# A change to a kernel

A Trainium2 kernel in raw Bass. Each change is traced through the code before it is run; then its result is given, and at the end why.

## The inputs

From the reference program:

~~~python
D_MODEL = 1024
BATCH = 1
SEQ = 256
DEPTH = 2
GRID_W = 64
HEAD_DIM = 64
EPS = 1e-6
ROPE_THETA = 10000.0
Q_BLOCK = 128
NEG_INF = -1e30
NA_HEADS = 4
NA_WIN_ROWS = 8
NA_WIN_COLS = 16
GQA_Q_HEADS = 6
GQA_KV_HEADS = 2
DIL_GROUPS = ((128, 1), (512, 4), (2048, 16))
DIL_HEADS_PER_GROUP = 2
DIL_HEADS = len(DIL_GROUPS) * DIL_HEADS_PER_GROUP
QA_W = NA_HEADS * HEAD_DIM
QB_W = GQA_Q_HEADS * HEAD_DIM
QC_W = DIL_HEADS * HEAD_DIM
KA_W = NA_HEADS * HEAD_DIM
KB_W = GQA_KV_HEADS * HEAD_DIM
KC_W = DIL_HEADS * HEAD_DIM
Q_W = QA_W + QB_W + QC_W
KV_W = KA_W + KB_W + KC_W
N_BRANCHES = 3
GATE_W = N_BRANCHES * D_MODEL
IN_W = Q_W + 2 * KV_W + GATE_W
BR_A = NA_HEADS * HEAD_DIM
BR_B = GQA_Q_HEADS * HEAD_DIM
BR_C = DIL_HEADS_PER_GROUP * HEAD_DIM
BRANCH_W = BR_A + BR_B + BR_C
FFN_DIM = 2816
N_EXPERTS = 8
TOP_K = 2
EXPERT_DIM = 3584
kernel_name = 'hybrid_gated_mixer_encoder'
_drawn_inputs = setup_inputs
def setup_inputs(seed: int = 0) -> dict:
    key = jax.random.key(seed)
    ks = jax.random.split(key, 12)
    n_dense = (DEPTH + 1) // 2
    n_moe = DEPTH // 2
    f32 = jnp.float32
    nrm = jax.random.normal
    x = nrm(ks[0], (BATCH, SEQ, D_MODEL), f32)
    norm_gains = 1.0 + 0.1 * nrm(ks[1], (DEPTH, 2, D_MODEL), f32)
    w_in = nrm(ks[2], (DEPTH, D_MODEL, IN_W), f32) * D_MODEL ** -0.5
    qk_gains = 1.0 + 0.1 * nrm(ks[3], (DEPTH, 3, 2, HEAD_DIM), f32)
    na_rpb = 0.1 * nrm(ks[4], (DEPTH, NA_HEADS, 2 * NA_WIN_ROWS - 1, 2 * NA_WIN_COLS - 1), f32)
    branch_scale = jnp.concatenate([
        jnp.full((BR_A,), BR_A ** -0.5, f32),
        jnp.full((BR_B,), BR_B ** -0.5, f32),
        jnp.full((BR_C,), BR_C ** -0.5, f32)])
    w_branch = nrm(ks[5], (DEPTH, BRANCH_W, D_MODEL), f32) * branch_scale[None, :, None]
    w_out = nrm(ks[6], (DEPTH, D_MODEL, D_MODEL), f32) * D_MODEL ** -0.5
    ffn_w_gu = nrm(ks[7], (n_dense, D_MODEL, 2 * FFN_DIM), f32) * D_MODEL ** -0.5
    ffn_w_down = nrm(ks[8], (n_dense, FFN_DIM, D_MODEL), f32) * FFN_DIM ** -0.5
    moe_router = nrm(ks[9], (n_moe, D_MODEL, N_EXPERTS), f32) * D_MODEL ** -0.5
    moe_w_gu = nrm(ks[10], (n_moe, N_EXPERTS, D_MODEL, 2 * EXPERT_DIM), f32) * D_MODEL ** -0.5
    moe_w_down = nrm(ks[11], (n_moe, N_EXPERTS, EXPERT_DIM, D_MODEL), f32) * EXPERT_DIM ** -0.5
    return {'x': x, 'norm_gains': norm_gains, 'w_in': w_in, 'qk_gains': qk_gains,
            'na_rpb': na_rpb, 'w_branch': w_branch, 'w_out': w_out,
            'ffn_w_gu': ffn_w_gu, 'ffn_w_down': ffn_w_down, 'moe_router': moe_router,
            'moe_w_gu': moe_w_gu, 'moe_w_down': moe_w_down}
def setup_inputs(seed=0):
    import zlib
    import numpy as np
    out = dict(_drawn_inputs(seed))
    spreads = {}
    factors = {}
    for name, (base, spread) in spreads.items():
        noise = np.random.default_rng([zlib.crc32(name.encode()), seed]).standard_normal(out[name].shape)
        drawn = base * np.exp(spread * noise) if base else spread * noise
        out[name] = __import__('jax').numpy.asarray(drawn.astype(out[name].dtype))
    for name, factor in factors.items():
        out[name] = (out[name] * factor).astype(out[name].dtype)
    return out
~~~

## The kernel

This version passes the check below. Parts that the changes do not touch are left out, as marked.

~~~python
from contextlib import ExitStack
import numpy as np
import concourse.bass as bass
from concourse import mybir
F32 = mybir.dt.float32
F32R = mybir.dt.float32r
I32 = mybir.dt.int32
ALU = mybir.AluOpType
ACT = mybir.ActivationFunctionType
AX_X = mybir.AxisListType.X
P = 128
SEQ, D_MODEL, DEPTH = 256, 1024, 2
BLOCKS = SEQ // P
DC = D_MODEL // P
# ... lines 15 to 18 left out
SCALE = HEAD ** -0.5
# ... lines 20 to 37 left out
EXPERTS, EXPERT_DIM = 8, 3584
SLOTS = 96
# ... lines 40 to 51 left out
TOKENS = 32
TOKEN_GROUPS = SLOTS // TOKENS
# ... lines 54 to 57 left out
STREAMS = 4
PARTS = 2
Y_STREAM = D_MODEL // STREAMS
STREAM = (COLS, EXPERT_DIM // STREAMS - COLS)
ACT_COL = (0, STREAM[0])
CHUNKS = [STREAMS * width // P for width in STREAM]
# ... lines 64 to 77 stand in the diff
C_ROPE = C_COLM + GRID_W
C_ZERO = C_ROPE + 2 * 2 * BLOCKS * HEAD
C_END = C_ZERO + D_MODEL
ROWS = SLOTS
NO_ROW = EXPERTS * ROWS
NO_Y = NO_ROW - ROWS
def softmax_units():
    v0 = 0
# ... lines 86 to 102 left out
DUOS = [(v, g) for v in range(NV) for g in range(len(UNITS[2 * v][0]))]
# ... lines 104 to 118 left out
    for layer in range(DEPTH):
        tiles += [("qkv", layer, n) for n in range(QKV_TILES)]
        tiles += [("gate", layer, n) for n in range(GATE_TILES)]
# ... lines 122 to 137 left out
DOWN = down_tiles()
# ... lines 139 to 142 left out
    for part in range(PARTS):
        for kind in "gu":
# ... lines 145 to 153 left out
def build(nc, x_in, norm_gains, w_in, qk_gains, na_rpb, w_branch, w_out, ffn_w_gu, ffn_w_down,
# ... lines 155 to 165 left out
    with ExitStack() as ctx:
        def sb(name, cols, dt=F32, scope=ctx):
            return scope.enter_context(nc.sbuf_tensor(name, [P, cols], dt))
# ... lines 169 to 172 left out
        def sem(name):
            return ctx.enter_context(nc.semaphore(name))
        bank = [ctx.enter_context(nc.psum_tensor(f"bank{i}", [P, 512], F32)) for i in range(8)]
# ... lines 176 to 178 left out
        (b_raw, b_hi), (b2_raw, b_lo) = sb_split("b", DC * SEQ), sb_split("b2", DC * SEQ)
        x_sb = sb("x_sb", BLOCKS * D_MODEL)
        h_sb = sb("h_sb", BLOCKS * D_MODEL)
        cst = sb("cst", C_BAND)
        qk_gain = sb("qk_gain", 6 * HEAD)
# ... lines 184 to 190 stand in the diff
        head_ss = sb("head_ss", BLOCKS * QK_HEADS)
        head_rstd = sb("head_rstd", BLOCKS * QK_HEADS)
        neg_max = sb("neg_max", NU * BLOCKS)
        exp_sum = sb("exp_sum", NU * BLOCKS)
# ... lines 195 to 214 left out
        late = sb("late", D_MODEL)
# ... lines 216 to 227 left out
        hT = [pair(a_hi, a_lo, DC * SEQ, SEQ), pair(b_hi, b_lo, DC * SEQ, SEQ)]
# ... lines 229 to 232 left out
        pickedT = a_raw[:, D_MODEL:D_MODEL + DC * SLOTS].rearrange("p (c t) -> p c t", t=SLOTS)
# ... lines 234 to 246 left out
        rope_a, rope_b = prob_area, probT_rope[:, 0:6 * SEQ]
        probT = probT_rope[:, 0:8 * SEQ].rearrange("p (s e c t) -> p s e c t", s=2, e=2, c=2)
# ... lines 249 to 255 stand in the diff
        esum = exp_sum[:, :].rearrange("p (u b) -> p u b", b=BLOCKS)
        rsum = exp_rsum[:, :].rearrange("p (u b) -> p u b", b=BLOCKS)
        ident = cst[:, C_IDENT:C_IDENT + P]
# ... lines 259 to 265 stand in the diff
        mod16 = attn_cst[:, C_MOD16 - C_BAND:C_COLM - C_BAND]
        colmask = attn_cst[:, C_COLM - C_BAND:C_ROPE - C_BAND]
        rope_cs = attn_cst[:, C_ROPE - C_BAND:C_ZERO - C_BAND].rearrange("p (r s b d) -> p r s b d", r=2, s=2, b=BLOCKS)
        ffn_act = [score_area[:, i * 512:(i + 1) * 512] for i in range(2)]
        at = [TOKEN_GROUPS * STREAM[0]]
# ... lines 271 to 283 stand in the diff
        row_at = rows_f[:, two * EXPERTS:(two + BLOCKS) * EXPERTS].rearrange("p (b e) -> p b e", b=BLOCKS)
        row_f = rows_f[:, (two + BLOCKS) * EXPERTS:]
        pairs = sorting[:, 0:EXPERTS * EXPERTS].rearrange("p (a b) -> p a b", b=EXPERTS)
        count, key, order, lowest, highest, position, cap, margin, is_last = [
# ... lines 288 to 291 left out
            "p (k b) -> p k b", k=2)
# ... lines 293 to 300 stand in the diff
        lo_ready = sem("lo_ready")
        w_used = sem("w_used")
        gainT_done, gainT_ready = sem("gainT_done"), sem("gainT_ready")
        sumsq_done, rstd_ready = sem("sumsq_done"), sem("rstd_ready")
        h_ready, xT_done = sem("h_ready"), sem("xT_done")
        hT_hi_ready, hT_ready = sem("hT_hi_ready"), sem("hT_ready")
# ... lines 307 to 318 left out
        sigmoid_done, y_done, y_read = sem("sigmoid_done"), sem("y_done"), sem("y_read")
# ... lines 320 to 330 stand in the diff
        rows_zeroed, ranks_ready, dispatched, picked_loaded = (
            sem("rows_zeroed"), sem("ranks_ready"), sem("dispatched"), sem("picked_loaded"))
# ... lines 333 to 336 left out
        dve_step = sem("dve_step")
        pool_step = sem("pool_step")
        expert_rank = sem("expert_rank")
# ... lines 340 to 419 left out
        def passes(eng, first_picks, body, next_round=None):
# ... lines 421 to 430 left out
            if OVER:
                eng.wait_ge(most_ready, 1)
                count = eng.value_load(most[0:1, 0:1], min_val=0, max_val=2 * SEQ)
# ... lines 434 to 439 left out
        def _(sp):
# ... lines 441 to 475 left out
            def load_tile(j, e):
# ... lines 477 to 484 left out
                part, first, n = DOWN[t]
# ... lines 486 to 535 left out
            if OVER:
                sp.wait_ge(most_ready, 1)
                count = sp.value_load(most[0:1, 0:1], min_val=0, max_val=2 * SEQ)
# ... lines 539 to 546 left out
        def _(pool):
            steps = [0]
            def own(ins):
                steps[0] += 1
                ins.then_inc(pool_step, 1)
                pool.wait_ge(pool_step, steps[0])
# ... lines 553 to 566 left out
            def norm_power(k):
                for b in range(BLOCKS):
# ... lines 569 to 571 left out
                    nc.gpsimd.tensor_tensor(rstd[:, b:b + 1], first, neg_half[:, 0:1], ALU.pow).then_inc(rstd_ready, 1)
            def head_power(layer, n):
# ... lines 574 to 577 left out
                half = neg_half[:, 0:BLOCKS * (hi - lo)].rearrange("p (b h) -> p b h", b=BLOCKS)
                nc.gpsimd.tensor_tensor(hr[:, :, lo:hi], v, half, ALU.pow).then_inc(head_rstd_ready, 1)
# ... lines 580 to 602 left out
            def bias_mask(layer):
                pool.wait_ge(bias_loaded, 16 * BLOCKS * 2 * NA_HEADS * (layer + 1))
                v = bias_sb[:, :].rearrange("p (n c) -> p n c", c=GRID_W)
                nc.gpsimd.tensor_tensor(v, v, colmask.unsqueeze(1).broadcast_to([P, v.shape[1], GRID_W]),
                                        ALU.add).then_inc(bias_ready, 1)
            for layer in range(DEPTH):
# ... lines 609 to 617 left out
                if layer + 1 < DEPTH:
                    pool.wait_ge(score_masked, MASKED * (layer + 1))
                    load_bias(layer + 1)
                norm_power(2 * layer + 1)
# ... lines 622 to 631 stand in the diff
            own(nc.gpsimd.tensor_scalar(row_at, position.unsqueeze(1).broadcast_to([P, BLOCKS, EXPERTS]),
                                        float(ROWS), None, ALU.mult))
            own(nc.gpsimd.tensor_tensor(row_at, row_at, ranks, ALU.add))
            own(nc.gpsimd.tensor_tensor(rank, ranks, cap.unsqueeze(1).broadcast_to([P, BLOCKS, EXPERTS]), ALU.subtract))
# ... lines 636 to 647 left out
            pool.wait_ge(h_scaled, BLOCKS)
# ... lines 649 to 654 left out
            pool.wait_ge(y_stored, Y_ZEROED + 16 * STREAMS * (EXPERTS - 1))
# ... lines 656 to 659 left out
        def _(act):
            gains_by_layer = qk_gains.rearrange("l a b d -> l (a b d)")
            split = Splitter(act, "hi")
            def norm_squares(k):
                for b in range(BLOCKS):
                    if k == 0:
                        act.wait_ge(x_loaded[b], 16)
                    for half in range(2):
                        if k:
                            act.wait_ge(x_ready, 4 * (k - 1) + 2 * b + half + 1)
                            act.wait_ge(rstd_ready, BLOCKS * k)
                        cols = slice(half * 512, (half + 1) * 512)
                        nc.scalar.activation(h[:, b, cols], x[:, b, cols], ACT.Square, scale=D_MODEL ** -0.5,
                                             accum_out=sumsq[:, 2 * b + half:2 * b + half + 1]).then_inc(sumsq_done, 1)
            def hT_hi(k):
                for c in range(DC):
                    if c < 4:
                        act.wait_ge(xT_done, 4 * k + c + 1)
                    else:
                        act.wait_ge(hT_ready, DC * k + c - 3)
# ... lines 680 to 708 left out
                last_tile = used(layer, "gate", p)
# ... lines 710 to 713 left out
            def exponents(layer, u):
                v, e = divmod(u, 2)
                act.wait_ge(max_ready, NU * layer + u + 1)
                for b in range(BLOCKS):
                    if UNITS[u][3] == "B":
                        src, scale = score_bank(DUOS.index((v, 0)), e)[:, b * SEQ:(b + 1) * SEQ], SCALE
                    else:
                        src, scale = soft(u)[:, b, :], 1.0
# ... lines 722 to 748 left out
            for layer in range(DEPTH):
# ... lines 750 to 798 left out
                split.dense(used(layer, "out", OUT_TILES - 1))
# ... lines 800 to 809 stand in the diff
                        gate_tile = used(layer // 2, "g", s)
                        split.dense(gate_tile + 2)
# ... lines 812 to 817 left out
                        if layer == 0 and s == 6:
                            act.dma_start(picked_rows[NO_ROW:NO_ROW + P, :], constants[:, C_ZERO:C_END]).then_inc(rows_zeroed, 16)
# ... lines 820 to 826 left out
                            act.wait_ge(ffn_act_ready, s - 1)
# ... lines 828 to 843 stand in the diff
                for part in range(PARTS):
                    act.wait_ge(w_used, moe_used(item, MOE_PLACE[("g", part, DC - 1)]))
                    for b in range(groups):
                        nc.scalar.activation(act_cols(b, part), bank[b][:, 0:STREAM[part]], ACT.Silu).then_inc(silu_done, 1)
# ... lines 848 to 850 left out
                if first:
                    act.wait_ge(y_stored, item * 16 * STREAMS + Y_ZEROED)
                for b in order:
# ... lines 854 to 858 left out
                    if not (first and more):
                        nc.scalar.copy(y_hi[:, cols], y_place(b)).then_inc(y_hi_ready, 1)
                    elif b == order[0]:
                        nc.scalar.copy(y_raw[:, cols], y_place(b)).then_inc(last_y_copied, 1)
                    elif b == order[1]:
                        nc.scalar.copy(y_raw[:, cols], y_place(b)).then_inc(y_copied, TOKEN_GROUPS + 1 - groups)
            passes(act, first_picks, expert)
        @block.vector
        def _(dve):
            steps = [0]
            def own(ins):
                steps[0] += 1
                ins.then_inc(dve_step, 1)
                dve.wait_ge(dve_step, steps[0])
            def norm_apply(k):
                for b in range(BLOCKS):
                    dve.wait_ge(rstd_ready, BLOCKS * k + b + 1)
# ... lines 876 to 879 left out
                if k == 0:
                    dve.wait_ge(gainT_done, 1)
                    nc.vector.tensor_copy(gainT[:, :], bank[0][:, 0:2 * DEPTH * DC]).then_inc(gainT_ready, 1)
                    dve.wait_ge(gainT_ready, 1)
                    split.dense(1)
                for c in range(DC):
# ... lines 886 to 889 left out
                    last.then_inc(hT_ready, 1)
# ... lines 891 to 991 left out
            def merge(layer, m):
# ... lines 993 to 998 left out
                if m >= 2:
                    dve.wait_ge(merged_ready, k - 1)
# ... lines 1001 to 1003 left out
                nc.vector.tensor_tensor(gate_yc[s], c[:, 0:SEQ], gatesT[:, 2 * DC + m, :], ALU.mult).then_inc(y_read, 1)
                dve.wait_ge(y_read, k + 1)
                own(nc.vector.tensor_tensor(gate_yab[s], gate_y[s][:, 0, :], gate_y[s][:, 1, :], ALU.add))
                nc.vector.tensor_tensor(gate_sum[s], gate_yab[s], gate_yc[s], ALU.add).then_inc(merged_sum, 1)
            def merged_lo_part(layer, m):
# ... lines 1009 to 1019 stand in the diff
                        dve.wait_ge(residual_done, 3 * k + i + 1)
# ... lines 1021 to 1023 left out
                    nc.vector.tensor_tensor(v, v, bank[i][:, :], ALU.add).then_inc(x_ready, 1)
            split = Splitter(dve, "lo")
            for layer in range(DEPTH):
# ... lines 1027 to 1051 left out
                for m in range(0, DC, 2):
# ... lines 1053 to 1056 left out
                    if not last:
                        split.dense(used(layer, "branch", m // 2) + 2)
                    merged_lo_part(layer, m)
                    merged_lo_part(layer, m + 1)
# ... lines 1061 to 1073 stand in the diff
                        if s >= 2:
                            dve.wait_ge(w_used, used(layer // 2, "d", s - 2))
                        hi, lo = [v[:, s % 2].rearrange("p j t -> p (j t)") for v in ffn_actT]
                        own(nc.vector.tensor_copy(hi, ffn_act[s % 2]))
                        nc.vector.tensor_tensor(lo, ffn_act[s % 2], hi, ALU.subtract).then_inc(ffn_act_ready, 1)
                    last_tile = used(layer // 2, "d", FFN_STEPS - 1)
                    split.dense(last_tile + 1)
                    add_residual(2 * layer + 1, last_tile)
# ... lines 1082 to 1126 stand in the diff
                own(nc.vector.tensor_tensor(pairs, key.unsqueeze(1).broadcast_to([P, EXPERTS, EXPERTS]),
                                            key.unsqueeze(2).broadcast_to([P, EXPERTS, EXPERTS]), ALU.is_lt))
                own(nc.vector.tensor_reduce(order, pairs, AX_X, ALU.add))
# ... lines 1130 to 1135 left out
                nc.vector.scalar_tensor_tensor(out=margin, in0=count, scalar=float(SLOTS), in1=cap,
                                               op0=ALU.add, op1=ALU.subtract).then_inc(position_ready, 1)
                dve.wait_ge(position_ready, 1)
                nc.vector.tensor_reduce(most[:, 0:1], margin, AX_X, ALU.max).then_inc(most_ready, 1)
                own(nc.vector.tensor_tensor(pairs, position.unsqueeze(1).broadcast_to([P, EXPERTS, EXPERTS]),
                                            iota8.unsqueeze(2).broadcast_to([P, EXPERTS, EXPERTS]), ALU.is_equal))
                own(nc.vector.tensor_copy(is_last, pairs[:, EXPERTS - 1, :]))
# ... lines 1143 to 1156 stand in the diff
                    dve.wait_ge(w_used, moe_used(item, MOE_PLACE[("u", part, DC - 1)]))
                    for b in range(groups):
                        dve.wait_ge(silu_done, units(item, first) + (part * groups + b + 1))
                        v = act_cols(b, part)
                        nc.vector.tensor_tensor(v, v, bank[3 + b][:, 0:STREAM[part]], ALU.mult).then_inc(act_ready, 1)
                def act_out(part):
                    for b in range(groups):
                        dve.wait_ge(act_ready, units(item, first) + (part * groups + b + 1))
                        nc.vector.transpose(actT[part][:, b], act_cols(b, part).rearrange("p (t c) -> p c t", t=TOKENS))\
                            .then_inc(actT_ready, 1)
                def add_rows(b):
                    dve.wait_ge(scattered, (on_chip(item) - 1) * BLOCKS + (b + 1))
                    for s in range(STREAMS):
                        v = x[:, b, s * Y_STREAM:(s + 1) * Y_STREAM]
                        nc.vector.scalar_tensor_tensor(out=v, in0=bank[SCATTER_BANKS[b][s]][:, 0:Y_STREAM],
                                                       scalar=gate_now[:, b:b + 1], in1=v,
                                                       op0=ALU.mult, op1=ALU.add).then_inc(banks_read, 1)
                def add_came(i):
                    k, b = divmod(i, BLOCKS)
                    dve.wait_ge(came_ready, 16 * 2 * BLOCKS)
                    nc.vector.scalar_tensor_tensor(out=x[:, b, :], in0=came[i], scalar=(w0, w1)[k][:, b:b + 1], in1=x[:, b, :],
                                                   op0=ALU.mult, op1=ALU.add).then_inc(dve_step, 1)
# ... lines 1179 to 1181 left out
                if scatters:
                    if first:
                        choose_tokens(last_two[:, 0])
                    else:
                        dve.wait_ge(banks_read, (on_chip(item) - 1) * BLOCKS * STREAMS)
                    nc.vector.tensor_copy(gate_now, last_two[:, 1] if first else gate_x[:, e, :]).then_inc(gate_now_ready, 1)
# ... lines 1188 to 1201 left out
                if scatters:
                    for n, b in enumerate(y_order(groups)):
                        cols = slice(b * Y_STREAM, (b + 1) * Y_STREAM)
                        dve.wait_ge(y_hi_ready, y_units(item, first) + (n + 1))
                        nc.vector.tensor_tensor(y_lo[:, cols], y_place(b), y_hi[:, cols], ALU.subtract).then_inc(y_ready, 1)
# ... lines 1207 to 1223 left out
        def _(pe):
# ... lines 1225 to 1234 left out
            def product(place, lhs, rhs, first, last):
                nc.tensor.matmul(place, lhs[0], rhs[0], start=first, stop=False)
                nc.tensor.matmul(place, lhs[0], rhs[1], start=False, stop=False)
                return nc.tensor.matmul(place, lhs[1], rhs[0], start=False, stop=last)
# ... lines 1239 to 1300 left out
            def attention(layer):
# ... lines 1302 to 1323 left out
                        gate_w[0] = dense_tile("gate", layer, p, DC)
# ... lines 1325 to 1390 left out
                def project_out(n):
                    w = dense_tile("out", layer, n, 2)
                    pe.wait_ge(merged_ready, DC * layer + 2 * n + 2)
# ... lines 1394 to 1408 left out
            def dense_ffn(layer):
                def gate_up(s):
                    for g, kind in enumerate("gu"):
# ... lines 1412 to 1414 left out
                        for j in range(2):
                            for c in range(DC):
                                if s == 0 and g == 0 and j == 0:
                                    pe.wait_ge(hT_ready, DC * (2 * layer + 1) + c + 1)
# ... lines 1419 to 1431 left out
                down(FFN_STEPS - 1)
# ... lines 1433 to 1464 stand in the diff
                        last.then_inc(picked_done, 1)
# ... lines 1466 to 1473 left out
            def first_picks(item, first):
                pe.wait_ge(h_scaled, BLOCKS)
                gather(item, first)
            def expert(item, e, more, first):
# ... lines 1478 to 1480 left out
                def places():
                    pe.wait_ge(choose_ready, on_chip(item) + 1)
# ... lines 1483 to 1489 left out
                def up(kind, part, after=None):
                    first_bank, width = 3 * "gu".index(kind), STREAM[part]
# ... lines 1492 to 1500 stand in the diff
                            pe.wait_ge(act_ready, units(item, first) + part * groups)
                        if kind == "u" and part == 0 and c == 0 and scatters:
                            pe.wait_ge(placeT_ready, on_chip(item))
                        for b in range(groups):
                            if kind == "g" and part == 0 and c == 0 and b == TOKEN_GROUPS - 1 and first:
                                pe.wait_ge(last_y_copied, item + 1)
# ... lines 1507 to 1513 left out
                def down(t):
                    w = moe_tile(item, "d", t, 0)
                    if t == 0:
                        if first:
                            pe.wait_ge(y_copied, item * 2 + 2)
                        pe.wait_ge(silu_done, units(item + 1, first))
                        pe.wait_ge(actT_ready, units(item, first) + groups)
                    part, first_chunk, n_chunks = DOWN[t]
# ... lines 1522 to 1560 left out
def constant_table():
    t = np.zeros((P, C_END), np.float32)
    p = np.arange(P)
    t[:, C_IDENT:C_IDENT + P] = np.eye(P)
    t[:, C_TRI:C_TRI + P] = p[:, None] < p[None, :]
# ... lines 1566 to 1572 stand in the diff
        near = np.abs(k[None, :] - (b * P + p)[:, None]) <= side
        t[:, C_BAND + b * SEQ:C_BAND + (b + 1) * SEQ] = np.where(near, 0, NEG)
    t[:, C_MOD4:C_MOD16] = np.where(np.arange(4)[None, :] == (p % 4)[:, None], 0, NEG)
# ... lines 1576 to 1608 left out
        args.append(nc.dram_tensor(name, a.shape, mybir.dt.from_np(a.dtype), kind="ExternalInput").ap())
# ... lines 1610 to 1613 left out
~~~

## The check

Each version is built for the chip and then run in the instruction-level simulator with its race detector on. The run must end, and the outputs must be finite and agree with the reference within bounds. A version can fail by a data race, a semaphore race, a deadlock, NaN or inf, wrong values, a read of memory that it has not written, or a refusal by the build. The simulator fills memory that was never written with NaN and refuses most reads of bytes that still belong to an earlier tile.

## Change 1, to the kernel above

~~~diff
--- before.py
+++ after.py
@@ -64,14 +64,20 @@
 PART_COL = (0, STREAMS * STREAM[0])
 MOE_RING = 16
 SCATTER_BANKS = ((3, 4, 5, 2), (6, 7, 0, 1))
+PICK_BANK = 6
 SINGLES = 4
+RANK_SHIFT = 1000.0
 C_IDENT = 0
 C_TRI = C_IDENT + P
 C_ONES = C_TRI + P
 C_IOTA = C_ONES + P
 C_IOTA8 = C_IOTA + SLOTS
 C_SPARE = C_IOTA8 + EXPERTS
-C_BAND = C_SPARE + 2 * BLOCKS
+C_SUM = C_SPARE + 2 * BLOCKS
+C_BELOW = C_SUM + EXPERTS
+C_SECOND = C_BELOW + EXPERTS * EXPERTS
+C_SHIFTED = C_SECOND + 2 * EXPERTS
+C_BAND = C_SHIFTED + SLOTS
 C_MOD4 = C_BAND + BLOCKS * SEQ
 C_MOD16 = C_MOD4 + 4
 C_COLM = C_MOD16 + 16
@@ -184,7 +190,7 @@
         gain_rows = sb("gain_rows", P)
         gainT = sb("gainT", 2 * DEPTH * DC)
         router_sb = sb("router_sb", DC * EXPERTS)
-        router_hi, router_lo = sb("router_hi", DC * EXPERTS, F32R), sb("router_lo", DC * EXPERTS, F32R)
+        router_wide = sb("router_wide", DC * TOKENS)
         neg_half = sb("neg_half", BLOCKS * QK_HEADS)
         sumsq = sb("sumsq", 2 * BLOCKS)
         rstd = sb("rstd", BLOCKS)
@@ -249,7 +255,7 @@
         tab = probT_rope[:, 6 * SEQ:].rearrange("p (k s b d) -> p k s b d", k=4, s=2, b=BLOCKS)
         qkg = qk_gain[:, :].rearrange("p (a b d) -> p a b d", a=3, b=2)
         gains = gainT[:, :].rearrange("p (k c) -> p k c", c=DC)
-        router, *router_parts = [v[:, :].rearrange("p (c e) -> p c e", c=DC) for v in (router_sb, router_hi, router_lo)]
+        router, router_scaled = [v[:, :].rearrange("p (c e) -> p c e", c=DC) for v in (router_sb, router_wide)]
         ss = head_ss[:, :].rearrange("p (b h) -> p b h", b=BLOCKS)
         hr = head_rstd[:, :].rearrange("p (b h) -> p b h", b=BLOCKS)
         nmax = neg_max[:, :].rearrange("p (u b) -> p u b", b=BLOCKS)
@@ -259,7 +265,11 @@
         tri = cst[:, C_TRI:C_TRI + P]
         ones = cst[:, C_ONES:C_ONES + P]
         iota = cst[:, C_IOTA:C_IOTA + SLOTS]
-        spare_row = cst[:, C_SPARE:C_BAND]
+        spare_row = cst[:, C_SPARE:C_SUM]
+        sum_parts = cst[:, C_SUM:C_BELOW]
+        below = cst[:, C_BELOW:C_SECOND].rearrange("p (e f) -> p e f", f=EXPERTS)
+        at_second, at_first = [cst[:, C_SECOND + i * EXPERTS:C_SECOND + (i + 1) * EXPERTS] for i in range(2)]
+        shifted = cst[:, C_SHIFTED:C_BAND]
         iota8 = cst[:, C_IOTA8:C_IOTA8 + EXPERTS]
         band = attn_cst[:, 0:C_MOD4 - C_BAND].rearrange("p (b k) -> p b k", b=BLOCKS)
         mod4 = attn_cst[:, C_MOD4 - C_BAND:C_MOD16 - C_BAND]
@@ -271,13 +281,14 @@
         def cut(n):
             at[0] += n
             return b_raw[:, at[0] - n:at[0]]
-        gain_row = late[:, :]
+        xT = b_raw[:, :].rearrange("p (b c t) -> p b c t", b=BLOCKS, t=P)
+        logit_parts = b2_raw[:, 0:SEQ]
         choose = cut(BLOCKS * SLOTS).rearrange("p (b t) -> p b t", b=BLOCKS)
-        logitsT = cut(SEQ)[0:EXPERTS, :]
         gate_now = cut(BLOCKS)
         def route_tile(i):
             return route[:, i * BLOCKS * EXPERTS:(i + 1) * BLOCKS * EXPERTS].rearrange("p (b e) -> p b e", b=BLOCKS)
-        lg, eq, cand, is_first, lg2, is_second, sel, gate, rank, gate_t, rank_t = [route_tile(i) for i in range(11)]
+        lg, eq, cand, is_first, beats, is_second, sel, gate, rank, gate_t, rank_t = [route_tile(i) for i in range(11)]
+        duels = b2_raw[:, SEQ:SEQ + 2 * BLOCKS * EXPERTS * EXPERTS].rearrange("p (k b e f) -> p k b e f", k=2, b=BLOCKS, f=EXPERTS)
         rank_x, gate_x = [v.rearrange("p b e -> p (b e)").rearrange("p (e b) -> p e b", b=BLOCKS) for v in (rank_t, gate_t)]
         two = 2 * BLOCKS
         row_of = rows_f[:, 0:two * EXPERTS].rearrange("p (k b e) -> p k b e", k=2, b=BLOCKS)
@@ -293,8 +304,8 @@
         def pick_tile(i):
             return pick[:, i * BLOCKS:(i + 1) * BLOCKS]
         x_loaded, ident_loaded, gains_loaded, cst_loaded = [sem(f"x_block{b}_loaded") for b in range(BLOCKS)], sem("ident_loaded"), sem("gains_loaded"), sem("cst_loaded")
-        router_loaded, router_hi_ready, router_ready = sem("router_loaded"), sem("router_hi_ready"), sem("router_ready")
-        logitsT_done, logitsT_ready = sem("logitsT_done"), sem("logitsT_ready")
+        router_loaded, router_zeroed, router_ready = sem("router_loaded"), sem("router_zeroed"), sem("router_ready")
+        xT_copied, logit_parts_done, logit_parts_ready = [sem("xT_copied_dve"), sem("xT_copied_act")], sem("logit_parts_done"), sem("logit_parts_ready")
         qk_gain_loaded, bias_loaded = sem("qk_gain_loaded"), sem("bias_loaded")
         slot_landed = [sem(f"slot{i}_landed") for i in range(MOE_RING)]
         hi_ready = sem("hi_ready")
@@ -320,11 +331,11 @@
         merged_sum, merged_hi_ready, merged_ready = sem("merged_sum"), sem("merged_hi_ready"), sem("merged_ready")
         residual_done, x_ready = sem("residual_done"), sem("x_ready")
         ffn_silu_done, ffn_act_ready = sem("ffn_silu_done"), sem("ffn_act_ready")
-        logits_done, gap_ready, gap_exp, sel_ready, rank_done, most_ready = (
-            sem("logits_done"), sem("gap_ready"), sem("gap_exp"), sem("sel_ready"), sem("rank_done"), sem("most_ready"))
+        logits_done, gap_ready, gap_exp, sel_ready, rank_done, count_done, most_ready = (
+            sem("logits_done"), sem("gap_ready"), sem("gap_exp"), sem("sel_ready"), sem("rank_done"), sem("count_done"), sem("most_ready"))
         choose_ready, gate_now_ready, picked_done, picked_ready = (
             sem("choose_ready"), sem("gate_now_ready"), sem("picked_done"), sem("picked_ready"))
-        gain_row_loaded, h_scaled = sem("gain_row_loaded"), sem("h_scaled")
+        h_scaled = sem("h_scaled")
         position_ready, who_ready = sem("position_ready"), sem("who_ready")
         y_copied, y_stored, came_ready = sem("y_copied"), sem("y_stored"), sem("came_ready")
         last_y_done, last_y_copied = sem("last_y_done"), sem("last_y_copied")
@@ -622,10 +633,6 @@
                 if layer + 1 < DEPTH:
                     pool.wait_ge(ffn_act_ready, FFN_STEPS // 2)
                     bias_mask(layer + 1)
-            pool.wait_ge(gain_row_loaded, 16)
-            pool.wait_ge(xT_done, 4 * 2 * DEPTH)
-            for b in range(BLOCKS):
-                nc.gpsimd.tensor_tensor(h[:, b, :], h[:, b, :], gain_row, ALU.mult).then_inc(h_scaled, 1)
             pool.wait_ge(ranks_ready, 1)
             pool.wait_ge(position_ready, 1)
             ranks = rank_x.rearrange("p e b -> p b e")
@@ -800,10 +807,9 @@
                 for m in range(DC - 2, DC):
                     merged_hi_part(layer, m)
                 split.dense(used(layer, "out", OUT_TILES - 1) + 2)
+                norm_squares(2 * layer + 1)
                 if layer == DEPTH - 1:
-                    act.wait_ge(merged_ready, DEPTH * DC)
-                    act.dma_start(gain_row, norm_gains[layer, 1].partition_broadcast(P)).then_inc(gain_row_loaded, 16)
-                norm_squares(2 * layer + 1)
+                    break
                 hT_hi(2 * layer + 1)
                 if layer % 2 == 0:
                     for s in range(FFN_STEPS):
@@ -828,16 +834,25 @@
                         nc.scalar.activation(ffn_act[s % 2], ffn_bank(s, 0)[:, :], ACT.Silu)\
                             .then_inc(ffn_silu_done, 1)
                     split.dense(used(layer // 2, "d", FFN_STEPS - 1) + 2)
+            act.wait_ge(xT_done, 4 * (2 * DEPTH - 1) + 3)
+            nc.scalar.copy(xT[:, 1, 0:4, :].rearrange("p c t -> p (c t)"), bank[6][:, :]).then_inc(xT_copied[1], 1)
+            act.wait_ge(xT_done, 4 * 2 * DEPTH)
+            nc.scalar.copy(xT[:, 1, 4:6, :].rearrange("p c t -> p (c t)"), bank[7][:, 0:2 * P]).then_inc(xT_copied[1], 1)
+            for b in range(BLOCKS):
+                act.wait_ge(rstd_ready, BLOCKS * (2 * DEPTH - 1) + b + 1)
+                nc.scalar.activation(h[:, b, :], x[:, b, :], ACT.Copy, scale=rstd[:, b:b + 1]).then_inc(h_scaled, 1)
             act.wait_ge(gap_ready, 1)
             nc.scalar.activation(pick_tile(5), pick_tile(4), ACT.Exp).then_inc(gap_exp, 1)
-            def picked_out(item, n):
+            def picked_out(item, n, first_bank=0):
                 for g in range(2):
                     act.wait_ge(picked_done, item * 2 + (g + 1))
-                    nc.scalar.copy(pickedT[:, 4 * g:4 * g + 4, 0:n],
-                                   bank[g][:, 0:4 * SLOTS].rearrange("p (c t) -> p c t", c=4)[:, :, 0:n])\
-                        .then_inc(picked_ready, 1)
+                    for c in range(4 * g, 4 * g + 4):
+                        at = c % 4 * SLOTS
+                        last = nc.scalar.activation(pickedT[:, c, 0:n], bank[first_bank + g][:, at:at + n], ACT.Copy,
+                                                    scale=gains[:, 2 * DEPTH - 1, c:c + 1])
+                    last.then_inc(picked_ready, 1)
             def first_picks(item, first):
-                picked_out(item, SLOTS)
+                picked_out(item, SLOTS, PICK_BANK if first else 0)
             def expert(item, e, more, first):
                 groups = GROUPS[e] if first else TOKEN_GROUPS
                 order = y_order(groups)
@@ -1009,11 +1024,13 @@
                 dve.wait_ge(merged_hi_ready, DC * layer + m + 1)
                 nc.vector.tensor_tensor(mergedT[1][:, m, :], gate_sum[m % 2], mergedT[0][:, m, :], ALU.subtract)\
                     .then_inc(merged_ready, 1)
-            def split_router():
+            def scale_router():
+                nc.vector.memset(router_wide[:, :], 0.0).then_inc(router_zeroed, 1)
                 dve.wait_ge(router_loaded, 16)
-                nc.vector.tensor_copy(router_hi[:, :], router_sb[:, :]).then_inc(router_hi_ready, 1)
-                dve.wait_ge(router_hi_ready, 1)
-                nc.vector.tensor_tensor(router_lo[:, :], router_sb[:, :], router_hi[:, :], ALU.subtract).then_inc(router_ready, 1)
+                dve.wait_ge(router_zeroed, 1)
+                nc.vector.tensor_tensor(router_scaled[:, :, 0:EXPERTS], router,
+                                        gains[:, 2 * DEPTH - 1, :].unsqueeze(2).broadcast_to([P, DC, EXPERTS]), ALU.mult)\
+                    .then_inc(router_ready, 1)
             def add_residual(k, last_tile):
                 for i in range(4):
                     if i < 3:
@@ -1061,13 +1078,15 @@
                 last_tile = used(layer, "out", OUT_TILES - 1)
                 split.dense(last_tile + 1)
                 add_residual(2 * layer, last_tile)
+                if layer == DEPTH - 1:
+                    break
                 norm_apply(2 * layer + 1)
                 if layer % 2 == 0:
                     for s in range(FFN_STEPS):
                         up_tile = used(layer // 2, "u", s)
                         split.dense(up_tile + 2)
                         if layer == 0 and s == 0:
-                            split_router()
+                            scale_router()
                         dve.wait_ge(ffn_silu_done, s + 1)
                         dve.wait_ge(w_used, up_tile)
                         own(nc.vector.tensor_tensor(ffn_act[s % 2], ffn_act[s % 2], ffn_bank(s, 1)[:, :], ALU.mult))
@@ -1082,45 +1101,60 @@
             v0, i0, v1, i1, gap, ex, den, w0, w1 = [pick_tile(i) for i in range(9)]
             def spread(v):
                 return v.unsqueeze(2).broadcast_to([P, BLOCKS, EXPERTS])
-            def greatest(logits, value, index, onehot):
-                own(nc.vector.tensor_reduce(value, logits, AX_X, ALU.max))
-                own(nc.vector.tensor_tensor(eq, logits, spread(value), ALU.is_ge))
-                own(nc.vector.scalar_tensor_tensor(out=cand, in0=eq, scalar=-float(EXPERTS),
-                                                   in1=iota8.unsqueeze(1).broadcast_to([P, BLOCKS, EXPERTS]),
-                                                   op0=ALU.mult, op1=ALU.add))
-                own(nc.vector.tensor_reduce(index, cand, AX_X, ALU.min))
-                own(nc.vector.tensor_tensor(onehot, cand, spread(index), ALU.is_equal))
-            dve.wait_ge(logitsT_done, 1)
-            nc.vector.tensor_copy(logitsT, bank[0][0:EXPERTS, 0:SEQ]).then_inc(logitsT_ready, 1)
+            for half in range(2):
+                dve.wait_ge(xT_done, 4 * (2 * DEPTH - 1) + half + 1)
+                nc.vector.tensor_copy(xT[:, 0, 4 * half:4 * half + 4, :].rearrange("p c t -> p (c t)"), bank[4 + half][:, :])\
+                    .then_inc(xT_copied[0], 1)
+            dve.wait_ge(xT_done, 4 * 2 * DEPTH + 1)
+            nc.vector.tensor_copy(xT[:, 1, 6:8, :].rearrange("p c t -> p (c t)"), bank[3][:, 0:2 * P]).then_inc(xT_copied[0], 1)
+            dve.wait_ge(logit_parts_done, 1)
+            nc.vector.tensor_copy(logit_parts, bank[0][:, 0:SEQ]).then_inc(logit_parts_ready, 1)
             dve.wait_ge(logits_done, 1)
             own(nc.vector.tensor_copy(lg, bank[0][:, SEQ:SEQ + BLOCKS * EXPERTS].rearrange("p (b e) -> p b e", b=BLOCKS)))
-            greatest(lg, v0, i0, is_first)
-            own(nc.vector.scalar_tensor_tensor(out=lg2, in0=is_first, scalar=-3e38, in1=lg, op0=ALU.mult, op1=ALU.add))
-            greatest(lg2, v1, i1, is_second)
-            nc.vector.tensor_tensor(gap, v1, v0, ALU.subtract).then_inc(gap_ready, 1)
-            nc.vector.tensor_tensor(sel, is_first, is_second, ALU.add).then_inc(sel_ready, 1)
-            dve.wait_ge(gap_exp, 1)
-            own(nc.vector.tensor_scalar(den, ex, 1.0, None, ALU.add))
-            own(nc.vector.reciprocal(w0, den))
-            own(nc.vector.tensor_tensor(w1, ex, w0, ALU.mult))
-            own(nc.vector.tensor_tensor(eq, is_first, spread(w0), ALU.mult))
-            own(nc.vector.tensor_tensor(cand, is_second, spread(w1), ALU.mult))
-            own(nc.vector.tensor_tensor(gate, eq, cand, ALU.add))
-            nc.vector.tensor_copy(gate_x, gate.rearrange("p b e -> p e b")).then_inc(y_copied, 2)
-            nc.vector.memset(gate_now, 0.0).then_inc(last_y_copied, 1)
-            dve.wait_ge(rank_done, 1)
-            own(nc.vector.scalar_tensor_tensor(out=rank, in0=bank[1][:, 0:BLOCKS * EXPERTS].rearrange("p (b e) -> p b e", b=BLOCKS),
-                                               scalar=1000.0, in1=sel, op0=ALU.add, op1=ALU.mult))
-            nc.vector.tensor_scalar(rank_x, rank.rearrange("p b e -> p e b"), -1000.0, None, ALU.add).then_inc(ranks_ready, 1)
-            dve.wait_ge(ranks_ready, 1)
-            nc.vector.tensor_copy(count, bank[1][:, BLOCKS * EXPERTS:(BLOCKS + 1) * EXPERTS]).then_inc(expert_rank, 1)
+            won, lost = duels[:, 0], duels[:, 1]
+            square_shape = [P, BLOCKS, EXPERTS, EXPERTS]
+            own(nc.vector.tensor_tensor(won, lg.unsqueeze(2).broadcast_to(square_shape),
+                                        lg.unsqueeze(3).broadcast_to(square_shape), ALU.is_ge))
+            own(nc.vector.tensor_tensor(won, won, below.unsqueeze(1).broadcast_to(square_shape), ALU.mult))
+            own(nc.vector.tensor_tensor(lost, won, won.rearrange("p b e f -> p b f e"), ALU.subtract))
+            own(nc.vector.tensor_reduce(beats, lost, AX_X, ALU.add))
+            nc.vector.tensor_tensor(sel, beats, at_second.unsqueeze(1).broadcast_to([P, BLOCKS, EXPERTS]), ALU.is_le)\
+                .then_inc(sel_ready, 1)
+            own(nc.vector.tensor_tensor(is_first, beats, at_first.unsqueeze(1).broadcast_to([P, BLOCKS, EXPERTS]), ALU.is_equal))
+            dve.wait_ge(sel_ready, 1)
+            own(nc.vector.tensor_tensor(is_second, sel, is_first, ALU.subtract))
             def over_slots(v):
                 return v.unsqueeze(2).broadcast_to([P, BLOCKS, SLOTS])
+            dve.wait_ge(rank_done, 1)
+            own(nc.vector.scalar_tensor_tensor(out=rank, in0=bank[2][:, 0:BLOCKS * EXPERTS].rearrange("p (b e) -> p b e", b=BLOCKS),
+                                               scalar=RANK_SHIFT, in1=sel, op0=ALU.add, op1=ALU.mult))
+            nc.vector.tensor_tensor(choose, shifted.unsqueeze(1).broadcast_to([P, BLOCKS, SLOTS]),
+                                    over_slots(rank[:, :, 0]), ALU.is_equal).then_inc(choose_ready, 1)
+            nc.vector.tensor_scalar(rank_x, rank.rearrange("p b e -> p e b"), -RANK_SHIFT, None, ALU.add).then_inc(ranks_ready, 1)
+            dve.wait_ge(count_done, 1)
+            nc.vector.tensor_copy(count, bank[1][:, 0:EXPERTS]).then_inc(expert_rank, 1)
+            own(nc.vector.tensor_tensor(cand, is_second, is_first, ALU.subtract))
+            own(nc.vector.tensor_tensor(cand, cand, lg, ALU.mult))
+            own(nc.vector.tensor_reduce(gap, cand, AX_X, ALU.add))
+            dve.wait_ge(rstd_ready, BLOCKS * 2 * DEPTH)
+            nc.vector.tensor_tensor(gap, gap, rstd[:, :], ALU.mult).then_inc(gap_ready, 1)
+            dve.wait_ge(expert_rank, 1)
+            dve.wait_ge(ranks_ready, 1)
+            nc.vector.memset(gate_now, 0.0).then_inc(last_y_copied, 1)
+            def weigh_tokens():
+                dve.wait_ge(gap_exp, 1)
+                own(nc.vector.tensor_scalar(den, ex, 1.0, None, ALU.add))
+                own(nc.vector.reciprocal(w0, den))
+                own(nc.vector.tensor_tensor(w1, ex, w0, ALU.mult))
+                own(nc.vector.tensor_tensor(eq, is_first, spread(w0), ALU.mult))
+                own(nc.vector.tensor_tensor(cand, is_second, spread(w1), ALU.mult))
+                own(nc.vector.tensor_tensor(gate, eq, cand, ALU.add))
+                nc.vector.tensor_copy(gate_x, gate.rearrange("p b e -> p e b")).then_inc(y_copied, 2)
+                dve.wait_ge(y_copied, 2)
             def choose_tokens(ranks):
                 nc.vector.tensor_tensor(choose, iota.unsqueeze(1).broadcast_to([P, BLOCKS, SLOTS]),
                                         over_slots(ranks), ALU.is_equal).then_inc(choose_ready, 1)
             def sort_experts():
-                dve.wait_ge(expert_rank, 1)
                 own(nc.vector.scalar_tensor_tensor(out=key, in0=count, scalar=float(EXPERTS), in1=iota8,
                                                    op0=ALU.mult, op1=ALU.add))
                 own(nc.vector.memset(key[:, 0:1], float(2 * EXPERTS * SEQ)))
@@ -1143,14 +1177,16 @@
                 own(nc.vector.tensor_tensor(pairs, pairs, iota8.unsqueeze(1).broadcast_to([P, EXPERTS, EXPERTS]), ALU.mult))
                 own(nc.vector.tensor_reduce(key, pairs, AX_X, ALU.add))
                 nc.vector.tensor_copy(who[:, :], key).then_inc(who_ready, 1)
+                weigh_tokens()
                 for k, v in enumerate((rank_x, gate_x)):
                     own(nc.vector.tensor_tensor(last_parts[:, k], v.rearrange("p e b -> p b e"),
                                                 is_last.unsqueeze(1).broadcast_to([P, BLOCKS, EXPERTS]), ALU.mult))
                     own(nc.vector.tensor_reduce(last_two[:, k], last_parts[:, k], AX_X, ALU.add))
             def first_picks(item, first):
-                choose_tokens(rank_x[:, 0, :])
                 if first:
                     sort_experts()
+                else:
+                    choose_tokens(rank_x[:, 0, :])
             def expert(item, e, more, first):
                 groups = GROUPS[e] if first else TOKEN_GROUPS
                 def act_product(part):
@@ -1433,32 +1469,48 @@
             for layer in range(DEPTH):
                 norm_transposes(2 * layer)
                 attention(layer)
+                if layer == DEPTH - 1:
+                    break
                 norm_transposes(2 * layer + 1)
                 if layer % 2 == 0:
                     dense_ffn(layer)
+            k = 2 * DEPTH - 1
+            for b in range(BLOCKS):
+                for half in range(2):
+                    pe.wait_ge(x_ready, 4 * (k - 1) + 2 * b + half + 1)
+                    for c in range(4):
+                        split = b == BLOCKS - 1 and half == 1
+                        place = bank[3][:, (c - 2) * P:(c - 1) * P] if split and c >= 2 else bank[4 + 2 * b + half][:, c * P:(c + 1) * P]
+                        last = nc.tensor.transpose(place, x[:, b, (4 * half + c) * P:(4 * half + c + 1) * P], ident)
+                        if c == 3 or (split and c == 1):
+                            last.then_inc(xT_done, 1)
             pe.wait_ge(router_ready, 1)
-            for c in range(DC):
-                pe.wait_ge(hT_ready, DC * (2 * DEPTH - 1) + c + 1)
-                last = product(bank[0][0:EXPERTS, 0:SEQ], [v[:, c, :] for v in router_parts],
-                               [v[:, c, :] for v in hT[1]], c == 0, c == DC - 1)
-            last.then_inc(logitsT_done, 1)
-            pe.wait_ge(logitsT_ready, 1)
+            for half in range(2):
+                pe.wait_ge(xT_copied[0], 2 + half)
+                pe.wait_ge(xT_copied[1], 1 + half)
+                for s in range(STREAMS):
+                    c = 4 * half + s
+                    last = nc.tensor.matmul(bank[0][s * TOKENS:(s + 1) * TOKENS, 0:SEQ], router_scaled[:, c, :], xT[:, :, c, :],
+                                            start=half == 0, stop=half == 1)
+            last.then_inc(logit_parts_done, 1)
+            pe.wait_ge(logit_parts_ready, 1)
             for b in range(BLOCKS):
-                last = nc.tensor.transpose(bank[0][:, SEQ + b * EXPERTS:SEQ + (b + 1) * EXPERTS],
-                                           logitsT[:, b * P:(b + 1) * P], ident[0:EXPERTS, 0:EXPERTS])
+                last = nc.tensor.matmul(bank[0][:, SEQ + b * EXPERTS:SEQ + (b + 1) * EXPERTS],
+                                        logit_parts[:, b * P:(b + 1) * P], sum_parts, start=True, stop=True)
             last.then_inc(logits_done, 1)
             pe.wait_ge(sel_ready, 1)
             sel = route_tile(6)
-            nc.tensor.matmul(bank[1][:, 0:EXPERTS], tri, sel[:, 0, :], start=True, stop=True)
-            nc.tensor.matmul(bank[1][:, EXPERTS:2 * EXPERTS], ones, sel[:, 0, :], start=True, stop=False)
-            nc.tensor.matmul(bank[1][:, EXPERTS:2 * EXPERTS], tri, sel[:, 1, :], start=False, stop=True)
-            nc.tensor.matmul(bank[1][:, 2 * EXPERTS:3 * EXPERTS], ones, sel[:, 0, :], start=True, stop=False)
-            nc.tensor.matmul(bank[1][:, 2 * EXPERTS:3 * EXPERTS], ones, sel[:, 1, :], start=False, stop=True).then_inc(rank_done, 1)
+            nc.tensor.matmul(bank[2][:, 0:EXPERTS], tri, sel[:, 0, :], start=True, stop=True)
+            nc.tensor.matmul(bank[2][:, EXPERTS:2 * EXPERTS], tri, sel[:, 1, :], start=True, stop=False)
+            nc.tensor.matmul(bank[2][:, EXPERTS:2 * EXPERTS], ones, sel[:, 0, :], start=False, stop=True).then_inc(rank_done, 1)
+            nc.tensor.matmul(bank[1][:, 0:EXPERTS], ones, sel[:, 0, :], start=True, stop=False)
+            nc.tensor.matmul(bank[1][:, 0:EXPERTS], ones, sel[:, 1, :], start=False, stop=True).then_inc(count_done, 1)
             def gather(item, first=False):
                 pe.wait_ge(choose_ready, 1 if first else on_chip(item) + 1)
+                first_bank = PICK_BANK if first else 0
                 for c in range(DC):
                     for b in range(BLOCKS):
-                        last = nc.tensor.matmul(bank[c // 4][:, (c % 4) * SLOTS:(c % 4 + 1) * SLOTS],
+                        last = nc.tensor.matmul(bank[first_bank + c // 4][:, (c % 4) * SLOTS:(c % 4 + 1) * SLOTS],
                                                 h[:, b, c * P:(c + 1) * P], choose[:, b, :],
                                                 start=(b == 0), stop=(b == BLOCKS - 1))
                     if c % 4 == 3:
@@ -1492,9 +1544,11 @@
                     for c in range(DC):
                         w = moe_tile(item, kind, part, c)
                         if kind == "g" and part == 0 and c == 0:
-                            pe.wait_ge(picked_ready, item * 2 + 2)
+                            pe.wait_ge(picked_ready, 1 if first and e == 0 else item * 2 + 2)
                             if not first:
                                 pe.wait_ge(banks_read, (on_chip(item) - 1) * BLOCKS * STREAMS)
+                        if first and e == 0 and kind == "g" and part == 0 and c == DC // 2:
+                            pe.wait_ge(picked_ready, 2)
                         if kind == "g" and part and c == 0:
                             pe.wait_ge(silu_done, units(item, first) + part * groups)
                         if kind == "u" and part and c == 0:
@@ -1566,7 +1620,12 @@
     t[:, C_ONES:C_ONES + P] = 1
     t[:, C_IOTA:C_IOTA + SLOTS] = np.arange(SLOTS)
     t[:, C_IOTA8:C_IOTA8 + EXPERTS] = np.arange(EXPERTS)
-    t[:, C_SPARE:C_BAND] = NO_ROW + P * np.arange(2 * BLOCKS)[None, :] + p[:, None]
+    t[:, C_SPARE:C_SUM] = NO_ROW + P * np.arange(2 * BLOCKS)[None, :] + p[:, None]
+    t[:, C_SUM:C_BELOW] = (p % TOKENS)[:, None] == np.arange(EXPERTS)[None, :]
+    t[:, C_BELOW:C_SECOND] = (np.arange(EXPERTS)[None, :] < np.arange(EXPERTS)[:, None]).reshape(1, -1)
+    t[:, C_SECOND:C_SECOND + EXPERTS] = np.arange(EXPERTS) - (EXPERTS - 2)
+    t[:, C_SECOND + EXPERTS:C_SHIFTED] = np.arange(EXPERTS) - (EXPERTS - 1)
+    t[:, C_SHIFTED:C_BAND] = RANK_SHIFT + np.arange(SLOTS)
     k = np.arange(SEQ)
     side = DIL_GROUPS[0][0] // 2
     for b in range(BLOCKS):
~~~

### Trace

1. The diff, hunk by hunk.
- Constants: `PICK_BANK`, `RANK_SHIFT`, and `C_SUM` to `C_SHIFTED`. `cst` grows by 8 + 64 + 16 + 96 = 184 columns.
- `router_hi` and `router_lo` (128 columns) give way to `router_wide` (256).
- New views: `sum_parts`, `below`, `at_second`, `at_first`, `shifted`, `xT` over `b_raw`, `logit_parts` and `duels` over `b2_raw`. `gain_row` and `logitsT` go.
- Semaphores: `xT_copied`, `logit_parts_*`, `router_zeroed` and `count_done` come; `gain_row_loaded` goes.
- Pool: the gain multiply of `h` goes.
- Scalar: early `break`, copies of banks 6 and 7, `h` by `ACT.Copy`, gains applied in `picked_out`.
- Vector: `scale_router`, `break`, the duel ranking, an early `choose`, `weigh_tokens` moved into `sort_experts`.
- Tensor: `x` transposed raw, logits in four column tiles, ranks in bank 2, counts in bank 1, first gather in banks 6 and 7, finer `picked_ready` waits.
- The constant table is filled to match.

2. Space: (184 + 128) * 4 = 1,248 bytes per partition. The total cannot be formed from the printed lines. `router_wide` rearranged with c = 8 gives [P, 8, 32]. `xT` needs 2 * 8 * 128 = 2048 columns, exactly `DC * SEQ`. `duels` ends at 256 + 256 = 512, inside `b2_raw`.

3. Do the transposes count rightly? Before them `xT_done` stands at 12. The groups give 13 (bank 4), 14 (bank 5), 15 (bank 6), 16 (bank 7, c = 0, 1) and 17 (bank 3, c = 2, 3). Vector waits for 13 and 14, then `4 * 2 * DEPTH + 1` = 17. Scalar waits for `4 * 3 + 3` = 15, then 16. Bank 3 columns are (c - 2) * 128, so 0:256, as read. The split keeps PE out of bank 7 while Scalar reads it.

4. Does a transpose overwrite a bank still in use? `add_residual(2)` reads banks 0 to 3 and raises `x_ready` from 9 to 12. The transposes use banks 4 to 7 until b = 1, half = 1, which waits for 12; only then is bank 3 written. The branch products precede the transposes on PE, and the Trainium skill's TensorE page says matmuls complete in program order, so `xT_done` = 13 also means the products' operands in `b_raw` have been read.

5. Logits. Half 0 needs b0 c0-3 (Vector 1) and b1 c0-3 (Scalar 1); the waits are 2 and 1. Half 1 needs Vector 3 and Scalar 2; the waits are 3 and 2. Outputs are `bank[0][s*32:(s+1)*32, 0:256]`, with `start` at half 0. Would one stream's start clear another's sum? The skill's PSUM page gives the zero region as bank times written 32-partition quadrant; each stream owns one quadrant, so no. The second product sums rows with p % 32 == e, and columns 8 to 31 of the wide router are zeroed first, with `router_zeroed` awaited. Its two starts touch finished outputs only, after `logit_parts_ready`.

6. Ranking. `won[e,f]` = lg[f] >= lg[e], kept for f < e. `lost[e,f]` subtracts `won[f,e]`. The row sum is (lower f beating e) minus (higher f beaten by e), so the number beating e is sum + 7 - e. Second or better means sum <= e - 6, the value of `at_second`; first means sum == e - 7. For e = 0 winning against all, the sum is -7. For e = 7 losing to one, the sum is 1 = 7 - 6. Ties fall to the lower index. The operands carry three free dimensions, which fit the three-dimensional tensor pattern.

7. Scaling. The logits lack `rstd`, which is positive and so preserves order; `gap` is multiplied by `rstd` after `rstd_ready` >= 8, which the two Pool increments for k = 3 reach. The gain is folded into the router by feature and into `pickedT` by `gains[:, 3, c:c+1]`, a per-partition feature scale. `h` is x * rstd, unscaled, for both gather and dispatch. Scalar's square pass writes `h` earlier, and the `rstd_ready` wait follows from those squares.

8. `choose`. `rank` = (r + 1000) * sel; `shifted` = 1000 + slot; unselected tokens hold 0 and match nothing. Block 1 uses tri * sel1 + ones * sel0. `choose` sits at columns from `TOKEN_GROUPS * STREAM[0]` in `b_raw`, over `xT`; `rank_done` follows the last `xT` read on PE. The same covers `gate_now`.

9. Bank 1: is the count read finished before PE writes gate products there? Expert 0, c = 0, b = 1 writes bank 1 before the `last_y_copied` wait at b = 2. PE has by then waited for `picked_ready` >= 1. Scalar raises that only after `act.wait_ge(gap_ready, 1)`, and Vector issues the count copy several instructions before `gap`. The skill calls VectorE's queue strict FIFO, with a drain before the next operation starts, and the intervening `own` calls await operations issued after the copy. The edge exists.

10. Bank 2: `rank` is read under `own`, and `last_y_copied` comes from the later `memset`. Bank 0: `lg` is read under `own` before `sel`. Banks 6 and 7: PE had `xT_copied[1]` >= 2 before the gather, and Scalar copies from `first_bank + g`, equal to 6 + g for `first`. Later rounds use 0 on both sides.

11. `picked_ready`: 1 covers chunks 0 to 3, and the wait for 2 stands at c = 4 before that chunk is used. Other experts keep `item * 2 + 2`.

12. Can the moved weights deadlock? Vector raises `gap_ready` before `sort_experts`; Scalar answers with `gap_exp` before it needs `picked_done`. PE `down` waits for `y_copied` >= 2, raised in `weigh_tokens`. Scalar's own `y_copied` increments come after that `down`, so Vector's wait for 2 can only be met by its own increment.

13. Could Pool collide with the moved writes of `eq`, `cand` and `gate`? After `position_ready` Pool visibly uses `row_at`, `rank` and `ranks`. The middle of that block is left out. The shown lines put no Pool access on the moved tiles.

14. `h` scaling on Scalar uses `ACT.Copy` with a per-partition scale, an operand the skill allows. Dispatch still waits for `h_scaled` = 2. Removed waits on `hT_ready` for k = 3 went with their users in the printed code.

15. Weighing: no certain fault appears. The riskiest access is PE's write of bank 1 after the count read, closed by `act.wait_ge(gap_ready, 1)` ahead of `picked_out`. The residual risk lies in left-out Pool and Sync lines and the unknown space total. The forecast is a pass.

Verdict before the run: it passes the check (chance of passing: 77 in 100).

### Result

The version passed the check.

## Why change 1 passed

A near version failed with a data race:

~~~text
PsumBankConflict: PSUM bank conflict (core 0): DVE READ(bank2) and the earlier PE WRITE(bank2) both use PSUM bank 2, partitions 0-31, and nothing orders them: the earlier instruction is PE instruction #3824 and engine DVE is only synchronized with PE instructions through #3822.
Prior Instruction I-10644 :  PE Matmult out=[dt.float32@bank2_set+16:[[512, 128], [1, 8]]] in=[dt.float32@route_set+104:[[176, 128], [1, 8]], dt.float32@cst_set+256:[[676, 128], [1, 128]]] start_tensor_calc=False stop_tensor_calc=True tile_size=(128, 128) tile_position=(0, 0)  update:S[count_done]++1
[cut]
~~~

From that version to this one:

~~~diff
--- before.py
+++ after.py
@@ -1133,5 +1133,5 @@
             nc.vector.tensor_scalar(rank_x, rank.rearrange("p b e -> p e b"), -RANK_SHIFT, None, ALU.add).then_inc(ranks_ready, 1)
             dve.wait_ge(count_done, 1)
-            nc.vector.tensor_copy(count, bank[2][:, BLOCKS * EXPERTS:(BLOCKS + 1) * EXPERTS]).then_inc(expert_rank, 1)
+            nc.vector.tensor_copy(count, bank[1][:, 0:EXPERTS]).then_inc(expert_rank, 1)
             own(nc.vector.tensor_tensor(cand, is_second, is_first, ALU.subtract))
             own(nc.vector.tensor_tensor(cand, cand, lg, ALU.mult))
@@ -1504,6 +1504,6 @@
             nc.tensor.matmul(bank[2][:, EXPERTS:2 * EXPERTS], tri, sel[:, 1, :], start=True, stop=False)
             nc.tensor.matmul(bank[2][:, EXPERTS:2 * EXPERTS], ones, sel[:, 0, :], start=False, stop=True).then_inc(rank_done, 1)
-            nc.tensor.matmul(bank[2][:, 2 * EXPERTS:3 * EXPERTS], ones, sel[:, 0, :], start=True, stop=False)
-            nc.tensor.matmul(bank[2][:, 2 * EXPERTS:3 * EXPERTS], ones, sel[:, 1, :], start=False, stop=True).then_inc(count_done, 1)
+            nc.tensor.matmul(bank[1][:, 0:EXPERTS], ones, sel[:, 0, :], start=True, stop=False)
+            nc.tensor.matmul(bank[1][:, 0:EXPERTS], ones, sel[:, 1, :], start=False, stop=True).then_inc(count_done, 1)
             def gather(item, first=False):
                 pe.wait_ge(choose_ready, 1 if first else on_chip(item) + 1)
~~~

The place where this could most easily have broken is the split of ranks and counts over two semaphores. PE raises `rank_done` after the three rank matmuls and goes on with the two count matmuls, while Vector, released by `rank_done`, reads the ranks from `bank[2][:, 0:BLOCKS * EXPERTS]`. In the near version the counts went to `bank[2][:, 2 * EXPERTS:3 * EXPERTS]`. The message shows it: the PE write at `bank2_set+16`, which updates `count_done`, against a DVE read of bank 2, with DVE synchronised with PE only through #3822 and the write at #3824. The columns are disjoint, but the skill's PSUM page and the message both apply the rule by bank and partitions, not by address.

Here the counts go to `bank[1][:, 0:EXPERTS]`, so the rank read of bank 2 may overlap them. Vector reads the counts from bank 1 only after `dve.wait_ge(count_done, 1)`. PE's next writes to banks 1 and 2 are expert products, behind `picked_ready`; Scalar raises that only after `act.wait_ge(gap_ready, 1)`, and Vector raises `gap_ready` after `own` waits that follow both reads. The first gather uses `PICK_BANK`, banks 6 and 7, so it does not meet them either.

On a chip. No chip run of this version is shown, and a pass in the simulator leaves that open.

The trace in hindsight. The forecast was right, but the trace did not reach the deciding overlap. Step 10 closes bank 2 with "`rank` is read under `own`", which orders only what follows the read; what protects the read from the two count matmuls issued after `rank_done` is that they write bank 1. Step 15 names the riskiest access, and step 9 closes that later reuse of bank 1 soundly through `gap_ready`. Step 8 speaks only of the `xT` reads on PE; the `xT` writes of Vector and Scalar precede those reads through `xT_copied`, so it stands. Step 13 rests on left-out Pool lines and step 2 leaves the space total open; the pass settles both for the build and the simulator.

To carry over. When one semaphore is split so that a reader starts before the producer's last matmuls, check that those later matmuls wait for the read or write another PSUM bank or 32-partition quadrant than the one being read, even if the columns are disjoint.
